# A change to a kernel

A Trainium2 kernel in raw Bass. Each change is traced through the code before it is run; then its result is given, and at the end why.

## The inputs

From the reference program:

~~~python
D_MODEL = 1024
BATCH = 1
SEQ = 512
DEPTH = 2
DEC_BATCH = 1
DEC_SEQ = 64
PAST_LEN = 1024
CHUNK = 64
N_PREV_CHUNKS = 8
N_BAND = N_PREV_CHUNKS + 1
BAND_ROWS = N_PREV_CHUNKS * CHUNK
D_MIX = D_MODEL
HEADS_A = 8
HEAD_DIM_A = 64
WIDTH_A = HEADS_A * HEAD_DIM_A
HEADS_R = 4
HEAD_DIM_R = 128
WIDTH_R = HEADS_R * HEAD_DIM_R
N_PROJ = 3 * WIDTH_A + 4 * WIDTH_R
REL_CLIP = 2 * CHUNK
D_FF = -(-8 * D_MODEL // (3 * 256)) * 256
ROPE_BASE = 10000.0
RMS_EPS = 1e-6
GN_EPS = 1e-5
NEG_INF = -1e30
kernel_name = "hybrid_band_attn_retention_stream_step"
_drawn_inputs = setup_inputs
def setup_inputs(seed: int = 0) -> dict:
    key = jax.random.key(seed)
    ks = jax.random.split(key, 16)
    a_rows = min(BAND_ROWS, PAST_LEN)
    nrm = lambda k, shape, s: jax.random.normal(k, shape, jnp.float32) * s
    return {
        "x_prompt": nrm(ks[0], (BATCH, SEQ, D_MODEL), 1.0),
        "x_sample": nrm(ks[1], (DEC_BATCH, DEC_SEQ, D_MODEL), 1.0),
        "cache_a_k": nrm(ks[2], (DEPTH, DEC_BATCH, a_rows, HEADS_A, HEAD_DIM_A), 1.0),
        "cache_a_v": nrm(ks[3], (DEPTH, DEC_BATCH, a_rows, HEADS_A, HEAD_DIM_A), 1.0),
        "state_ret": nrm(ks[4], (DEPTH, DEC_BATCH, HEADS_R, HEAD_DIM_R, HEAD_DIM_R), 0.5),
        "norm_mix": 1.0 + nrm(ks[5], (DEPTH, D_MODEL), 0.02),
        "w_in": nrm(ks[6], (DEPTH, D_MODEL, N_PROJ), D_MODEL ** -0.5),
        "q_norm": 1.0 + nrm(ks[7], (DEPTH, HEAD_DIM_A), 0.02),
        "k_norm": 1.0 + nrm(ks[8], (DEPTH, HEAD_DIM_A), 0.02),
        "rel_table": nrm(ks[9], (DEPTH, HEADS_A, 2 * REL_CLIP + 1), 0.1),
        "ret_norm": 1.0 + nrm(ks[10], (DEPTH, WIDTH_R), 0.02),
        "w_out": nrm(ks[11], (DEPTH, D_MIX, D_MODEL), D_MIX ** -0.5),
        "norm_ffn": 1.0 + nrm(ks[12], (DEPTH, D_MODEL), 0.02),
        "w_gate": nrm(ks[13], (DEPTH, D_MODEL, D_FF), D_MODEL ** -0.5),
        "w_up": nrm(ks[14], (DEPTH, D_MODEL, D_FF), D_MODEL ** -0.5),
        "w_down": nrm(ks[15], (DEPTH, D_FF, D_MODEL), D_FF ** -0.5),
    }
def setup_inputs(seed=0):
    import zlib
    import numpy as np
    out = dict(_drawn_inputs(seed))
    spreads = {}
    factors = {'q_norm': 8.0,
     'k_norm': 2.693,
     'rel_table': 4.834,
     'ret_norm': 4.476,
     'norm_ffn': 2.759,
     'cache_a_k': 8.0,
     'cache_a_v': 8.0}
    for name, (base, spread) in spreads.items():
        noise = np.random.default_rng([zlib.crc32(name.encode()), seed]).standard_normal(out[name].shape)
        drawn = base * np.exp(spread * noise) if base else spread * noise
        out[name] = __import__('jax').numpy.asarray(drawn.astype(out[name].dtype))
    for name, factor in factors.items():
        out[name] = (out[name] * factor).astype(out[name].dtype)
    return out
~~~

## The kernel

This version passes the check below. Parts that the changes do not touch are left out, as marked.

~~~python
import concourse.bass as bass
from concourse import mybir
from contextlib import ExitStack
F32 = mybir.dt.float32
F32R = mybir.dt.float32r
ALU = mybir.AluOpType
ACT = mybir.ActivationFunctionType
P = 128
DEPTH = 2
D = 1024
KD = D // P
SEQ, DEC = 512, 64
TOK = SEQ + DEC
HALF = TOK // 2
QT = SEQ // P
TT = QT + 1
HA, DA = 8, 64
HR, DR = 4, 128
WA, WR = HA * DA, HR * DR
CHUNK = 64
# ... lines 21 to 28 left out
RING = 2
STRIP = 5 * P
LINE = STRIP + P - 1
GAINS = 2 * KD + 2 + WR // P
EV = RING + KD
RMS_EPS, GN_EPS = 1e-6, 1e-5
MASKED = 1e30
C_ID = 0
# ... lines 37 to 39 left out
C_KDEC = C_QDEC + HR * DEC
# ... lines 41 to 43 left out
C_EPS = C_ONE + 1
# ... lines 45 to 47 left out
def tok(t):
    return slice(t * P, t * P + rows(t))
def rows(t):
    return P if t < QT else DEC
def backwards(ap, n):
    dims = [list(d) for d in ap.ap]
    step, count = dims[-1]
    assert count == n
    dims[-1] = [-step, n]
    return bass.AP(tensor=ap.tensor, offset=ap.offset + step * (n - 1), ap=dims)
def build(nc, x_prompt, x_sample, cache_k, cache_v, state_in, norm_mix, w_in, q_norm, k_norm, rel_table,
# ... lines 59 to 61 left out
    with ctx:
        ROW = TOK * 4
        base = (nc.sbuf_base + 31) // 32 * 32
        A_X = base
        A_MIX = A_X + KD * ROW
# ... lines 67 to 73 stand in the diff
        x = place("x", [P, KD, TOK], F32, A_X)
        mix = place("mix", [P, KD, 2, TOK], F32R, A_MIX)
        qk = place("qk", [P, 2 * WA // P, TOK], F32, A_SH)
# ... lines 77 to 82 stand in the diff
        A_T = A_SH + 24 * ROW
# ... lines 84 to 96 stand in the diff
        gate = qk[:, 4:8, :]
        kd_tok = place("kd_tok", [P, RING, TT, P], F32, A_SH)
        st_tmp = place("st_tmp", [P, 2, DR], F32, A_SH + 5120)
        st_swap = place("st_swap", [P, 2, DR], F32, A_SH + 6144)
        st_out = place("st_out", [P, RING, 2, DR], F32, A_SH + 7168)
# ... lines 102 to 107 left out
        w_hi = place("w_hi", [P, RING, FT, P], F32R, A_W + RING * UNIT)
        w_lo = place("w_lo", [P, RING, FT, P], F32R, A_W + 2 * RING * UNIT)
        def sb(name, shape, dt=F32):
            return ctx.enter_context(nc.sbuf_tensor(name, shape, dt))
        cst = sb("cst", [P, C_ALL])
# ... lines 113 to 132 stand in the diff
        gni = sb("gni", [P, TT])
        ps = ctx.enter_context(nc.psum_tensor("ps", [P, 8, 512], F32))
        def sem(name):
            return ctx.enter_context(nc.semaphore(name))
        raw_loaded = [sem(f"raw_loaded{s}") for s in range(RING)]
        hi_done, lo_done, w_used, evacuated = sem("hi_done"), sem("lo_done"), sem("w_used"), sem("evacuated")
        ident_in, const_in, gains_in, gains_ps, gains_set, gain_cur = (sem(n) for n in (
# ... lines 140 to 147 left out
        rope_rows = sem("rope_rows")
        qk_sq_hi, qk_sq_lo = sem("qk_sq_hi"), sem("qk_sq_lo")
        qk_stat, qk_root, qk_inv, qk_hi, qk_lo, qk_bcast, qk_normed = (sem(n) for n in (
            "qk_stat", "qk_root", "qk_inv", "qk_hi", "qk_lo", "qk_bcast", "qk_normed"))
        ret_ready, tok_ps, tok_evac, g_silu = (sem(n) for n in ("ret_ready", "tok_ps", "tok_evac", "g_silu"))
        ka_out, va_out = sem("ka_out"), sem("va_out")
        strip_loaded = [sem(f"strip_loaded{s}") for s in range(RING)]
        strip_masked = sem("strip_masked")
# ... lines 156 to 165 stand in the diff
            "kd_ps", "kd_evac", "r_ps", "decayed", "sv_done", "qd_ready"))
        bn_parts, bn_done, gn_root, gn_inv, gn_normed, or_ps, or_done, or_hi, or_lo = (sem(n) for n in (
            "bn_parts", "bn_done", "gn_root", "gn_inv", "gn_normed", "or_ps", "or_done", "or_hi", "or_lo"))
        st_ps, st_sum, st_swapped, st_done = (sem(n) for n in ("st_ps", "st_sum", "st_swapped", "st_done"))
        st_stored = [sem(f"st_stored{s}") for s in range(RING)]
        gate_silu, act_f, act_hi, act_lo = (sem(n) for n in ("gate_silu", "act_f", "act_hi", "act_lo"))
        passed = {e.engine: sem(f"passed_{i}") for i, e in enumerate((nc.gpsimd, nc.scalar, nc.vector, nc.tensor))}
        y_ps, y_out = sem("y_ps"), sem("y_out")
        y_copied = [sem(f"y_copied{i}") for i in range(2)]
        block = ctx.enter_context(nc.Block())
        ident = cst[:, C_ID:C_ID + P]
# ... lines 177 to 179 left out
        def halves(ap):
            return ap.rearrange("p (a b) -> p a b", a=2)
        def head_rows(h):
            return slice(DA * (h % 2), DA * (h % 2) + DA)
        def x_count(l, which):
            return U_LAYER * l + (RING if which == 0 else U_IN + EV)
        def wait_apart(eng, *waits):
            for semaphore, count in waits:
                eng.wait_ge(semaphore, count)
            eng.sem_inc(passed[eng.engine], 1)
# ... lines 190 to 218 stand in the diff
        def _(sp):
            sp.dma_start(cst[:, C_ID:C_ID + P], const[:, C_ID:C_ID + P]).then_inc(ident_in, 16)
            for s in range(2):
                c = slice(D // 2 * s, D // 2 * s + D // 2)
# ... lines 223 to 262 left out
            sp.wait_ge(ka_out, 32 * DEPTH)
            sp.wait_ge(va_out, 32 * DEPTH)
            for s in range(RING):
                sp.wait_ge(st_stored[s], 2 * 16 * HR // RING * DEPTH)
        @block.gpsimd
        def _(pool):
            pool.dma_start(work[0:DEPTH * HA, 2, 0:2 * REL + 1], rel_table.rearrange("l h r -> (l h) r")).then_inc(rel_in, 16)
            pool.wait_ge(line_made, 1)
# ... lines 271 to 288 stand in the diff
                    if p:
                        wait_apart(pool, (kct_ps, HA // 2 * l + p))
# ... lines 291 to 324 stand in the diff
                    wait_apart(pool, (st_done, HR * l + h + 1))
                    for i, dst in enumerate((ns_prompt, ns_sample)):
                        pool.dma_start(dst[l, 0, h], st_out[:, h % RING, i, :]).then_inc(st_stored[h % RING], 16)
        @block.scalar
        def _(eng):
# ... lines 330 to 363 left out
            with eng.Fori(0, DEPTH) as l:
# ... lines 365 to 377 left out
                for n in range(8):
# ... lines 379 to 382 left out
                    nc.scalar.activation(sq_hi[:, n, :], qk[:, n, :], ACT.Square).then_inc(qk_sq_hi, 1)
# ... lines 384 to 387 left out
                nc.scalar.activation(qk_root_col[:, 0:SEQ], ps[0:16, 6, :], ACT.Sqrt, scale=1.0 / DA,
                                     bias=cst[0:16, C_EPS:C_EPS + 1])
                nc.scalar.activation(qk_root_col[:, SEQ:TOK], ps[0:16, 7, 0:DEC], ACT.Sqrt, scale=1.0 / DA,
# ... lines 391 to 396 stand in the diff
                def half_unit(i):
                    if i % 2 == 0:
                        unit_hi(FIRST_HALF + i // 2 + 1)
                for i in range(PRE):
                    half_unit(i)
                    if i == 0:
                        for t in range(TT):
                            tok_copy(l, 0, va, t)
                for t in range(TT):
                    tok_copy(l, 1, vr, t)
                def cache_keys(p):
# ... lines 408 to 452 stand in the diff
                    nc.scalar.activation(mix[:, p, 0, :], q_rev[:, p, :], ACT.Copy).then_inc(ot_hi, 1)
                def ret_keys(h):
# ... lines 455 to 457 left out
                    for t in range(TT):
                        bank, c = (0, P * t) if t < QT else (1, 0)
                        last = nc.scalar.activation(kd_tok[0:rows(t), h % 2, t, :], ps[0:rows(t), bank, c:c + P], ACT.Copy,
                                                    scale=cst[0:rows(t), C_KDEC + HR * t + h:C_KDEC + HR * t + h + 1])
# ... lines 462 to 543 left out
        def _(dve):
# ... lines 545 to 596 left out
            with dve.Fori(0, DEPTH) as l:
# ... lines 598 to 610 left out
                for n in range(2):
# ... lines 612 to 618 stand in the diff
                last.then_inc(rope_rows, 1)
# ... lines 620 to 638 left out
                def half_unit(i):
                    n, half = FIRST_HALF + i // 2, i % 2
                    c = slice(HALF * half, HALF * half + HALF)
                    bank = ps[:, half_bank(i), 0:HALF]
                    if half == 0:
                        dve.wait_ge(half_ps, UNITS_H * l + n - FIRST_HALF + 1)
                    else:
                        projected(U_LAYER * l + n)
                    out = evacuated if half else half_out
                    if n < FIRST_HALF + 8:
                        if i >= 2:
                            dve.wait_ge(ret_ready, 16 * l + i - 1)
                        dst, H = qk_ret[:, n - FIRST_HALF, c], P // 2
                        nc.vector.tensor_tensor(dst, bank, rcos[:, c], ALU.mult)
                        nc.vector.tensor_tensor(vt[0:H, 0, c], bank[H:P, :], rsin[H:P, c], ALU.mult)
                        nc.vector.tensor_tensor(vt[H:P, 0, c], bank[0:H, :], rsin[0:H, c], ALU.mult).then_inc(out, 1)
                        dve.wait_ge(*(out, U_LAYER * l + n + EV + 1) if half else (out, UNITS_H * l + n - FIRST_HALF + 1))
                        nc.vector.tensor_tensor(dst, dst, vt[:, 0, c], ALU.add).then_inc(ret_ready, 1)
                    else:
                        j = n - FIRST_HALF - 8
                        if i == 16 + half:
                            dve.wait_ge(ret_ready, 16 * l + 16)
                        dst = vt[:, j, c] if j < 4 else gate[:, j - 4, c]
                        nc.vector.tensor_tensor(dst, bank, row_f[:, c], ALU.mult).then_inc(out, 1)
                    if half == 0:
                        unit_lo(n + 1)
                def qk_normalise(i):
# ... lines 666 to 669 left out
                    if j < 4:
# ... lines 671 to 673 left out
                        dst = backwards(q_rev[:, j, SEQ:TOK], DEC)
                    else:
                        nc.vector.scalar_tensor_tensor(src[0], src[0], g, ps[:, b, :], ALU.mult, ALU.mult)
                        dst = src[1]
                    nc.vector.scalar_tensor_tensor(dst, src[1], g, ps[:, b + 1, 0:DEC], ALU.mult, ALU.mult).then_inc(qk_normed, 1)
                dve.wait_ge(rope_rows, l + 1)
                for i in range(PRE):
                    if i == 0:
                        dve.wait_ge(tok_ps, 3 * TT * l + TT)
                    half_unit(i)
# ... lines 684 to 738 stand in the diff
                    c = SEQ - w if t < QT else SEQ - P
# ... lines 740 to 785 left out
                def states(h):
                    H = P // 2
# ... lines 788 to 898 left out
        def _(pe):
# ... lines 900 to 907 left out
            def unit(n, slot, nk, src, ready=None, bank=None, midway=None):
# ... lines 909 to 912 left out
                for k in range(nk):
# ... lines 914 to 916 left out
                        midway()
# ... lines 918 to 924 stand in the diff
                                            start=True, stop=True)
                last.then_inc(rms_stat, 1)
            def rms_spread(l, which):
                pe.wait_ge(rms_inv, 2 * l + which + 1)
                for t in range(TT):
                    r = rows(t)
                    dst = ps[:, 7, tok(t)] if t < QT else ps[:, 6, P:P + DEC]
# ... lines 932 to 962 left out
            with pe.Fori(0, DEPTH) as l:
# ... lines 964 to 989 left out
                def half_unit(i):
                    n, half = FIRST_HALF + i // 2, i % 2
                    if half == 0:
                        pe.wait_ge(lo_done, U_LAYER * l + n + RING + 1)
                    if i < 2:
                        pe.wait_ge(evacuated, U_LAYER * l + n - 2 + EV + 1)
                    elif half == 0:
                        pe.wait_ge(half_out, UNITS_H * l + n - FIRST_HALF)
                    else:
                        pe.wait_ge(evacuated, U_LAYER * l + n - 1 + EV + 1)
                    for k in range(KD):
                        for j, (w, part) in enumerate(PASSES):
                            last = nc.tensor.matmul(ps[:, half_bank(i), 0:HALF], w[:, n % 2, k, :],
                                                    mix[:, k, part, HALF * half:HALF * half + HALF],
                                                    start=k == 0 and j == 0, stop=k == KD - 1 and j == 2)
                    last.then_inc(w_used if half else half_ps, 1)
# ... lines 1006 to 1015 left out
                for i in range(PRE):
# ... lines 1017 to 1021 left out
                    elif i <= 4:
                        if i == 1:
                            pe.wait_ge(qk_lo, l + 1)
                            pe.wait_ge(tok_evac, 3 * TT * l + TT)
                        spread_roots(2 * i - 2)
                        spread_roots(2 * i - 1)
# ... lines 1028 to 1135 stand in the diff
                    if h:
                        pe.wait_ge(st_sum, HR * l + h)
                    for t in range(TT):
                        dst = ps[:, 0, tok(t)] if t < QT else ps[0:DEC, 1, 0:P]
                        last = nc.tensor.transpose(dst, qk_ret[:, 4 + h, tok(t)], ident)
# ... lines 1141 to 1184 left out
                def ret_out(h):
                    pe.wait_ge(gn_normed, HR * l + h + 1)
                    pe.wait_ge(st_sum, HR * l + h + 1)
                    for t in range(TT):
                        r = rows(t)
                        dst = ps[:, 0, tok(t)] if t < QT else ps[:, 1, 0:DEC]
                        last = nc.tensor.transpose(dst, o_tok[0:r, h % 2, t, :], ident[0:r, 0:r])
                    last.then_inc(or_ps, 1)
                pe.wait_ge(ret_ready, 16 * l + 16)
# ... lines 1194 to 1200 stand in the diff
                        half_unit(FIRST_R + AT_R.index(k))
# ... lines 1202 to 1205 left out
                    if k == 2:
                        pe.wait_ge(tok_evac, 3 * TT * l + 3 * TT)
# ... lines 1208 to 1283 left out
    scale = DR ** -0.5
# ... lines 1285 to 1304 left out
    return c.astype(np.float32), np.repeat(np.eye(16, dtype=np.float32), DA, axis=1), decay.astype(np.float32)
# ... lines 1306 to 1311 left out
    const, spread, decay = tables()
# ... lines 1313 to 1318 left out
    lines = nc.dram_tensor("bias_lines", (DEPTH * HA, 6 * P), F32, kind="Internal").ap()
# ... lines 1320 to 1322 left out
~~~

## The check

Each version is built for the chip and then run in the instruction-level simulator with its race detector on. The run must end, and the outputs must be finite and agree with the reference within bounds. A version can fail by a data race, a semaphore race, a deadlock, NaN or inf, wrong values, a read of memory that it has not written, or a refusal by the build. The simulator fills memory that was never written with NaN and refuses most reads of bytes that still belong to an earlier tile.

## Change 1, to the kernel above

~~~diff
--- before.py
+++ after.py
@@ -67,7 +67,8 @@
         A_SH = A_MIX + 2 * KD * ROW
         A_W = A_SH + 2 * KD * ROW + 2 * FT * ROW
         UNIT = FT * P * 4
-        A_MISC = A_W + 3 * RING * UNIT
+        A_ATT = A_W + 3 * RING * UNIT
+        A_MISC = A_ATT + 2 * RING * 2 * SEQ * 4
         def place(name, shape, dt, at):
             return nc.alloc_sbuf_tensor_at(name, shape, dt, offset=at)
         nc.alloc_sbuf_tensor("arena", [P, (A_MISC - base) // 4], F32)
@@ -77,6 +78,7 @@
         kc_tok = place("kc_tok", [P, QT, P], F32, A_SH)
         kc_t = place("kc_t", [P, SEQ], F32, A_SH + SEQ * 4)
         vc_tok = place("vc_tok", [P, RING, QT, P], F32, A_SH + 2 * SEQ * 4)
+        qbd = place("qbd", [P, RING, P], F32, A_SH + 2 * SEQ * 4 + RING * QT * P * 4)
         q_rev = place("q_rev", [P, WA // P, TOK], F32, A_SH + 8 * ROW)
         vt = place("vt", [P, 4, TOK], F32, A_SH + 12 * ROW)
         qk_ret = place("qk_ret", [P, 8, TOK], F32, A_SH + 16 * ROW)
@@ -84,13 +86,14 @@
         va = place("va", [P, TT, WA], F32, A_T)
         vr = place("vr", [P, TT, WR], F32, A_T + TT * WA * 4)
         qk_part = place("qk_part", [16, 2, TOK], F32R, A_T + TT * WA * 4)
+        spread = place("spread", [16, KD * P], F32, A_T)
         spread_r = place("spread_r", [16, KD * P], F32R, A_T + TT * WA * 4 + 2 * TOK * 4)
         sel_r = place("sel_r", [P, KD * 16], F32R, A_T + TT * WA * 4 + (2 * TOK + KD * P) * 4)
         assert 2 * TOK + KD * P + KD * 16 <= TT * WR
         sq_hi = place("sq_hi", [P, KD, TOK], F32R, A_SH + 8 * ROW)
         sq_lo = place("sq_lo", [P, KD, TOK], F32R, A_SH + 16 * ROW)
         A_S2 = A_T + 2 * TT * WA * 4
-        strip = place("strip", [P, RING, STRIP], F32, A_S2)
+        strip_even = place("strip_even", [P, 2, STRIP], F32, A_S2)
         dmask = place("dmask", [P, RING, SEQ], F32, A_S2 + RING * STRIP * 4)
         s_in = place("s_in", [P, HR, DR], F32, A_S2 + RING * STRIP * 4 + RING * SEQ * 4)
         assert A_S2 + RING * STRIP * 4 + RING * SEQ * 4 + HR * DR * 4 <= A_W
@@ -113,20 +116,23 @@
         row_f = sb("row_f", [P, TOK])
         rcos = sb("rcos", [P, TOK])
         rsin = sb("rsin", [P, TOK])
-        work = sb("work", [P, 3, TOK])
-        pt = sb("pt", [P, RING, SEQ])
-        o_tok = sb("o_tok", [P, RING, TT, P])
+        sc = place("sc", [P, RING, 2, SEQ], F32, A_ATT)
+        pt = place("pt", [P, RING, 2, SEQ], F32, A_ATT + RING * 2 * SEQ * 4)
+        work = place("work", [P, 3, TOK], F32, A_ATT)
+        o_tok = place("o_tok", [P, RING, TT, P], F32, A_ATT + RING * 2 * SEQ * 4)
+        sc_dec = sc.rearrange("p r a b -> p r (a b)")
+        strip_odd = sb("strip_odd", [P, 2, STRIP])
+        strips = (strip_even, strip_odd)
         qd = sb("qd", [P, RING, DEC])
-        spread = sb("spread", [16, KD * P])
         qk_root_col, qk_col = work[0:16, 1, :], work[0:16, 2, :]
-        gain_rows = pt[0:DEPTH * GAINS, 0, 0:P]
+        gain_rows = pt[0:DEPTH * GAINS, 0, 0, 0:P]
         gains = sb("gains", [P, DEPTH + 1, GAINS])
         gain = sb("gain", [P, GAINS])
         root = sb("root", [P, TT])
         inv = sb("inv", [P, TT])
-        least = sb("least", [P, 4])
-        sums = sb("sums", [P, RING, TT])
-        rsum = sb("rsum", [P, RING, TT])
+        least = sb("least", [P, RING, 2])
+        sums = sb("sums", [P, RING, 2])
+        rsum = sb("rsum", [P, RING, 2])
         bn = sb("bn", [P, TT, 6])
         mv = sb("mv", [P, TT, 2])
         gnr = sb("gnr", [P, TT])
@@ -156,10 +162,10 @@
         kc_loaded = sem("kc_loaded")
         vc_loaded = [sem(f"vc_loaded{s}") for s in range(RING)]
         kct_ps, kct_evac = sem("kct_ps"), sem("kct_evac")
-        s_ps, biased, exped, pt_ps, pt_dve, pt_act, pv_done = (sem(n) for n in (
-            "s_ps", "biased", "exped", "pt_ps", "pt_dve", "pt_act", "pv_done"))
-        sums_inv, o_normed, ot_ps, ot_out, ot_hi, ot_lo = (sem(n) for n in (
-            "sums_inv", "o_normed", "ot_ps", "ot_out", "ot_hi", "ot_lo"))
+        s_ps, biased, exped, sums_inv, p_scaled, pt_ps, pt_out, pv_done = (sem(n) for n in (
+            "s_ps", "biased", "exped", "sums_inv", "p_scaled", "pt_ps", "pt_out", "pv_done"))
+        qbd_zero, qbd_ready, spread_in_sb = sem("qbd_zero"), sem("qbd_ready"), sem("spread_in_sb")
+        ot_out, ot_hi, ot_lo = sem("ot_out"), sem("ot_hi"), sem("ot_lo")
         dmask_loaded = [sem(f"dmask_loaded{s}") for s in range(RING)]
         state_loaded = sem("state_loaded")
         kd_ps, kd_evac, r_ps, decayed, sv_done, qd_ready = (sem(n) for n in (
@@ -190,29 +196,21 @@
         FIRST_OUT = U_IN
         FIRST_FFN = U_IN + U_OUT
         DOWN = 2 * FT
-        ITEMS_A = [(h, t) for h in range(HA) for t in range(TT)]
+        PAIRS = HA // 2
+        ITEMS_A = [(p, t) for p in range(PAIRS) for t in range(TT)]
         ITEMS_R = [(h, t) for h in range(HR) for t in range(TT)]
         NA, NR = len(ITEMS_A), len(ITEMS_R)
-        STEPS_A = NA + 4
+        STEPS_A = NA + 2
         FIRST_HALF = 3 * WA // P
         UNITS_H = U_IN - FIRST_HALF
         PRE = 6
-        AT_A = [2] + [k for k in range(1, NA + 1) if k % TT in (0, TT - 1)] + [NA + 2]
+        AT_A = [k for k in range(STEPS_A) if k % TT != QT - 1]
         AT_R = [k for k in range(1, NR + 1) if k % TT in (0, TT - 1)]
         FIRST_R = PRE + len(AT_A)
         assert FIRST_R + len(AT_R) == 2 * UNITS_H and FIRST_R == 2 * (UNITS_H - HR)
         NORM_ORDER = [j + 4 * i for j in range(4) for i in range(2)]
         def tok_bank(group, t):
             return 4 + t % (4 if group < 2 else 3)
-        def by_act(k):
-            return ITEMS_A[k][1] >= QT - 1
-        def pt_out(l, k):
-            n = sum(by_act(j) == by_act(k) for j in range(k + 1))
-            total = sum(by_act(j) == by_act(k) for j in range(NA))
-            return (pt_act if by_act(k) else pt_dve, total * l + n)
-        def head_before(k):
-            h, i = divmod(k - 3, TT)
-            return h - 1 if i == 0 and 1 <= h <= HA else None
         def half_bank(i):
             return i % 2 if i < FIRST_R else 6 + i % 2
         @block.sync
@@ -271,18 +269,18 @@
             pool.dma_start(lines[:, 0:LINE], work[0:DEPTH * HA].rearrange("p a b -> p (a b)")[:, 0:LINE]).then_inc(line_out, 16)
             pool.wait_ge(raw_loaded[0], 16)
             pool.dma_start(cst[:, P:C_ALL], const[:, P:C_ALL]).then_inc(const_in, 16)
-            pool.dma_start(spread[:], spread_in).then_inc(const_in, 16)
             pool.wait_ge(line_out, 16)
             with pool.Fori(0, DEPTH) as l:
-                def load_strip(h):
-                    if h >= RING:
-                        wait_apart(pool, (biased, NA * l + TT * (h - RING + 1)))
-                    window = lines[bass.ds(l * HA + h, 1), 0:STRIP]
-                    src = bass.AP(tensor=window.tensor, offset=window.offset, ap=[[1, P], [1, STRIP]])
-                    pool.dma_start(strip[:, h % RING, :], src).then_inc(strip_loaded[h % RING], 16)
-                def mask_strip(h):
-                    wait_apart(pool, (strip_loaded[h % RING], 16 * (HA // RING) * l + 16 * (h // RING + 1)))
-                    nc.gpsimd.memset(strip[CHUNK:P, h % RING, STRIP - CHUNK:STRIP], MASKED).then_inc(strip_masked, 1)
+                def load_strips(p):
+                    if p >= RING:
+                        wait_apart(pool, (biased, NA * l + TT * (p - RING + 1)))
+                    for hh in range(2):
+                        window = lines[bass.ds(l * HA + 2 * p + hh, 1), 0:STRIP]
+                        src = bass.AP(tensor=window.tensor, offset=window.offset, ap=[[1, P], [1, STRIP]])
+                        pool.dma_start(strips[p % 2][:, hh, :], src).then_inc(strip_loaded[p % 2], 16)
+                def mask_strips(p):
+                    wait_apart(pool, (strip_loaded[p % 2], 32 * (PAIRS // RING) * l + 32 * (p // RING + 1)))
+                    nc.gpsimd.memset(strips[p % 2][CHUNK:P, :, STRIP - CHUNK:STRIP], MASKED).then_inc(strip_masked, 1)
                 def cache_of(src, p):
                     return src[l, 0, :, 2 * p:2 * p + 2, :].rearrange("(t p) h d -> p t (h d)", p=P)
                 def load_cached_keys(p):
@@ -291,34 +289,36 @@
                     pool.dma_start(kc_tok[:], cache_of(cache_k, p)).then_inc(kc_loaded, 16)
                 def load_cached_values(p):
                     if p >= RING:
-                        wait_apart(pool, (pv_done, NA * l + 2 * TT * (p - RING + 1)))
+                        wait_apart(pool, (pv_done, NA * l + TT * (p - RING + 1)))
                     pool.dma_start(vc_tok[:, p % RING, :, :], cache_of(cache_v, p)).then_inc(vc_loaded[p % RING], 16)
                 def load_mask(h):
                     if h >= RING:
                         wait_apart(pool, (decayed, NR * l + TT * (h - RING + 1)))
                     pool.dma_start(dmask[:, h % RING, :], decay[h]).then_inc(dmask_loaded[h % RING], 16)
                 wait_apart(pool, (w_used, U_LAYER * l + RING + 1))
+                pool.dma_start(spread[:], spread_in).then_inc(spread_in_sb, 16)
+                for p in range(RING):
+                    load_strips(p)
                 for h in range(RING):
-                    load_strip(h)
                     load_mask(h)
                 pool.dma_start(s_in[:], state_in[l, 0].rearrange("h d e -> d h e")).then_inc(state_loaded, 16)
-                for h in range(RING):
-                    mask_strip(h)
+                for p in range(RING):
+                    mask_strips(p)
                 wait_apart(pool, (qk_normed, 8 * l + 8))
                 load_cached_keys(0)
                 for p in range(RING):
                     load_cached_values(p)
+                nc.gpsimd.memset(qbd[0:DA, :, DA:P], 0.0)
+                nc.gpsimd.memset(qbd[DA:P, :, 0:DA], 0.0).then_inc(qbd_zero, 1)
                 wait_apart(pool, (tok_evac, 3 * TT * l + 2 * TT))
                 pool.dma_start(nk_prompt[l, 0].rearrange("(t p) h d -> p t (h d)", p=P), vr[:, 0:QT, :]).then_inc(ka_out, 16)
                 pool.dma_start(nk_sample[l, 0].rearrange("p h d -> p (h d)"), vr[0:DEC, QT, :]).then_inc(ka_out, 16)
                 load_cached_keys(1)
-                for h in range(RING, HA):
-                    load_strip(h)
-                    mask_strip(h)
-                    p = h // 2 + 1
-                    if h % 2 and p < HA // 2:
-                        load_cached_keys(p)
-                        load_cached_values(p)
+                for p in range(RING, PAIRS):
+                    load_strips(p)
+                    mask_strips(p)
+                    load_cached_values(p)
+                    load_cached_keys(p)
                 for h in range(HR):
                     if h + RING < HR:
                         load_mask(h + RING)
@@ -391,6 +391,7 @@
                                      bias=cst[0:16, C_EPS:C_EPS + 1]).then_inc(qk_root, 1)
                 unit_hi(11)
                 unit_hi(12)
+                eng.wait_ge(spread_in_sb, 16 * l + 16)
                 nc.scalar.activation(spread_r[:], spread[:], ACT.Copy)
                 eng.wait_ge(qk_inv, l + 1)
                 nc.scalar.activation(qk_part[:, 0, :], qk_col, ACT.Copy).then_inc(qk_hi, 1)
@@ -408,45 +409,51 @@
                     eng.wait_ge(kct_ps, HA // 2 * l + p + 1)
                     nc.scalar.activation(kc_t[:], ps[:, 6, :], ACT.Copy).then_inc(kct_evac, 1)
                 def attn_out(p):
-                    eng.wait_ge(ot_ps, HA // 2 * l + p + 1)
+                    eng.wait_ge(pv_done, NA * l + TT * (p + 1))
                     nc.scalar.activation(q_rev[:, p, 0:SEQ].rearrange("p (t q) -> p t q", t=QT),
-                                         backwards(ps[:, 7, :].rearrange("p (t q) -> p t q", t=QT), P), ACT.Copy)
-                    nc.scalar.activation(q_rev[:, p, SEQ:TOK], backwards(ps[:, 2, 0:DEC], DEC), ACT.Copy).then_inc(ot_out, 1)
+                                         backwards(ps[:, 6, :].rearrange("p (t q) -> p t q", t=QT), P), ACT.Copy)
+                    nc.scalar.activation(q_rev[:, p, SEQ:TOK], backwards(ps[:, 1, HALF:HALF + DEC], DEC), ACT.Copy).then_inc(ot_out, 1)
                 def probs_out(k):
-                    h, t = ITEMS_A[k]
+                    p, t = ITEMS_A[k]
                     eng.wait_ge(pt_ps, NA * l + k + 1)
-                    eng.wait_ge(pv_done, NA * l + k - 1)
+                    if k >= 2:
+                        eng.wait_ge(pv_done, NA * l + k - 1)
                     if t < QT:
-                        nc.scalar.activation(pt[:, k % 2, :], ps[:, 4 + k % 2, :], ACT.Copy).then_inc(pt_act, 1)
+                        w = P * (t + 1)
+                        nc.scalar.activation(pt[:, k % 2, :, 0:w], ps[:, 4:6, 0:w], ACT.Copy).then_inc(pt_out, 1)
                     else:
-                        c = QT * DEC
-                        nc.scalar.activation(pt[:, k % 2, 0:c], ps[:, 4 + k % 2, 0:c], ACT.Copy)
-                        nc.scalar.activation(pt[0:DEC, k % 2, c:c + DEC], ps[0:DEC, 4 + k % 2, c:c + DEC],
-                                             ACT.Copy).then_inc(pt_act, 1)
+                        nc.scalar.activation(pt[:, k % 2, 0, :], ps[:, 4, :], ACT.Copy)
+                        nc.scalar.activation(pt[0:DEC, k % 2, 1, 0:P], ps[0:DEC, 5, 0:P], ACT.Copy).then_inc(pt_out, 1)
                 def exponentials(k):
-                    h, t = ITEMS_A[k]
-                    r, w = rows(t), P * (t + 1) if t < QT else TOK
-                    if k >= 2 * TT:
-                        eng.wait_ge(sums_inv, HA * l + h - 1)
+                    p, t = ITEMS_A[k]
                     eng.wait_ge(biased, NA * l + k + 1)
-                    nc.scalar.activation(work[0:r, k % 3, 0:w], work[0:r, k % 3, 0:w], ACT.Exp, scale=-1.0,
-                                         bias=least[0:r, k % 4:k % 4 + 1],
-                                         accum_out=sums[0:r, h % 2, t:t + 1]).then_inc(exped, 1)
+                    if k >= 2:
+                        eng.wait_ge(sums_inv, NA * l + k - 1)
+                    if t < QT:
+                        for hh in range(2):
+                            e = sc[:, k % 2, hh, 0:P * (t + 1)]
+                            last = nc.scalar.activation(e, e, ACT.Exp, scale=-1.0, bias=least[:, k % 2, hh:hh + 1],
+                                                        accum_out=sums[:, k % 2, hh:hh + 1])
+                    else:
+                        e = sc_dec[:, k % 2, 0:TOK]
+                        last = nc.scalar.activation(e, e, ACT.Exp, scale=-1.0, bias=least[:, k % 2, 0:1],
+                                                    accum_out=sums[:, k % 2, 0:1])
+                    last.then_inc(exped, 1)
                 for k in range(STEPS_A):
-                    if k < NA and head_before(k - 1) in range(1, HA, 2):
-                        attn_out(head_before(k - 1) // 2)
-                    if k % (2 * TT) == 1 and k < NA:
-                        cache_keys(k // (2 * TT))
-                    if 0 <= k - 2 < NA and by_act(k - 2):
-                        probs_out(k - 2)
+                    if k >= TT + 2 and (k - 2) % TT == 0:
+                        attn_out((k - 2) // TT - 1)
                     if k < NA:
                         exponentials(k)
+                    if k % TT == 2 and k < NA:
+                        cache_keys(k // TT)
+                    if 1 <= k <= NA:
+                        probs_out(k - 1)
                     if k in AT_A:
                         half_unit(PRE + AT_A.index(k))
+                attn_out(PAIRS - 1)
                 eng.wait_ge(ka_out, 32 * l + 32)
                 for t in range(3):
                     tok_copy(l, 2, vr, t)
-                attn_out(HA // 2 - 1)
                 def attn_hi(p):
                     eng.wait_ge(w_used, U_LAYER * l + U_IN + RING)
                     eng.wait_ge(ot_out, HA // 2 * l + p + 1)
@@ -612,7 +619,7 @@
                     scaled(U_LAYER * l + n, n % 2, qk[:, n, :])
                 projected(U_LAYER * l + 2)
                 nc.vector.tensor_tensor(halves(qk[:, 2, :]), ps[:, 4:6, 0:HALF], halves(row_f[:]), ALU.mult).then_inc(evacuated, 1)
-                dve.wait_ge(const_in, 32)
+                dve.wait_ge(const_in, 16)
                 for dst, table in ((rcos, cos), (rsin, sin)):
                     nc.vector.tensor_tensor(dst[:, 0:SEQ], row_f[:, 0:SEQ], table, ALU.mult)
                     last = nc.vector.tensor_tensor(dst[:, SEQ:TOK], row_f[:, SEQ:TOK], table[:, 0:DEC], ALU.mult)
@@ -684,55 +691,58 @@
                     if 1 <= i <= 4:
                         qk_normalise(2 * i - 2)
                         qk_normalise(2 * i - 1)
+                def decode_queries(p):
+                    if p == 0:
+                        dve.wait_ge(qbd_zero, l + 1)
+                        dve.wait_ge(qk_normed, 8 * l + 8)
+                    if p >= RING:
+                        dve.wait_ge(s_ps, NA * l + TT * (p - RING + 1))
+                    nc.vector.tensor_copy(qbd[0:DA, p % 2, 0:DA], q_rev[0:DA, p, SEQ:TOK])
+                    nc.vector.tensor_copy(qbd[DA:P, p % 2, DA:P], q_rev[DA:P, p, SEQ:TOK]).then_inc(qbd_ready, 1)
                 def add_bias(k):
-                    h, t = ITEMS_A[k]
-                    r, w = rows(t), P * (t + 1) if t < QT else TOK
+                    p, t = ITEMS_A[k]
                     waits = [(s_ps, NA * l + k + 1)]
                     if t == 0:
-                        waits.append((strip_masked, HA * l + h + 1))
-                    if k >= 3:
-                        waits.append((pt_ps, NA * l + k - 2))
+                        waits.append((strip_masked, PAIRS * l + p + 1))
+                    if k >= 2:
+                        waits.append((pt_ps, NA * l + k - 1))
                     wait_apart(dve, *waits)
-                    if t < QT:
-                        src, bias = ps[:, 2 + t % 2, 0:w], strip[:, h % RING, STRIP - w:STRIP]
-                        dst = work[:, k % 3, 0:w]
-                    else:
-                        src, bias = ps[0:r, 2:4, 0:HALF], halves(strip[P - DEC:P, h % RING, 0:TOK])
-                        dst = halves(work[0:r, k % 3, :])
-                    nc.vector.tensor_tensor_reduce(out=dst, in0=src, in1=bias, scale=1.0, scalar=3e38, op0=ALU.add,
-                                                   op1=ALU.min, accum_out=least[0:r, k % 4:k % 4 + 1]).then_inc(biased, 1)
-                def probs_out(k):
-                    h, t = ITEMS_A[k]
-                    dve.wait_ge(pt_ps, NA * l + k + 1)
-                    if k >= 2:
-                        dve.wait_ge(pv_done, NA * l + k - 1)
-                    nc.vector.tensor_copy(pt[:, k % 2, 0:P * (t + 1)], ps[:, 4 + k % 2, 0:P * (t + 1)]).then_inc(pt_dve, 1)
-                def head_normalise(h):
-                    dve.wait_ge(exped, NA * l + TT * (h + 1))
-                    nc.vector.reciprocal(rsum[:, h % 2, 0:QT], sums[:, h % 2, 0:QT])
-                    nc.vector.reciprocal(rsum[0:DEC, h % 2, QT:TT], sums[0:DEC, h % 2, QT:TT]).then_inc(sums_inv, 1)
-                    dve.wait_ge(sums_inv, HA * l + h + 1)
-                    dve.wait_ge(pv_done, NA * l + TT * (h + 1))
-                    p, c = h // 2, DA * (h % 2)
-                    if p >= RING:
-                        dve.wait_ge(ot_ps, HA // 2 * l + p - 1)
-                    nc.vector.tensor_tensor(o_tok[:, p % 2, 0:QT, c:c + DA],
-                                            ps[:, 6 + h % 2, 0:QT * DA].rearrange("p (t d) -> p t d", t=QT),
-                                            rsum[:, h % 2, 0:QT].unsqueeze(2).to_broadcast([P, QT, DA]), ALU.mult)
-                    nc.vector.tensor_scalar(o_tok[0:DEC, p % 2, QT, c:c + DA], ps[0:DEC, 6 + h % 2, QT * DA:TT * DA],
-                                            rsum[0:DEC, h % 2, QT:TT], None, ALU.mult).then_inc(o_normed, 1)
+                    strip = strips[p % 2]
+                    for hh in range(2):
+                        if t < QT:
+                            r, w = slice(0, P), P * (t + 1)
+                            src, bias, dst = ps[:, 2 + hh, 0:w], strip[:, hh, STRIP - w:STRIP], sc[:, k % 2, hh, 0:w]
+                            c = hh
+                        else:
+                            r = head_rows(hh)
+                            src, bias = ps[r, 2:4, 0:HALF], halves(strip[P - DEC:P, hh, 0:TOK])
+                            dst = halves(sc_dec[r, k % 2, 0:TOK])
+                            c = 0
+                        last = nc.vector.tensor_tensor_reduce(out=dst, in0=src, in1=bias, scale=1.0, scalar=3e38, op0=ALU.add,
+                                                              op1=ALU.min, accum_out=least[r, k % 2, c:c + 1])
+                    last.then_inc(biased, 1)
+                def scale_probs(k):
+                    p, t = ITEMS_A[k]
+                    n = 2 if t < QT else 1
+                    dve.wait_ge(exped, NA * l + k + 1)
+                    nc.vector.reciprocal(rsum[:, k % 2, 0:n], sums[:, k % 2, 0:n]).then_inc(sums_inv, 1)
+                    dve.wait_ge(sums_inv, NA * l + k + 1)
+                    for hh in range(n):
+                        e = sc[:, k % 2, hh, 0:P * (t + 1)] if t < QT else sc_dec[:, k % 2, 0:TOK]
+                        last = nc.vector.tensor_scalar(e, e, rsum[:, k % 2, hh:hh + 1], None, ALU.mult)
+                    last.then_inc(p_scaled, 1)
                 def attn_lo(p):
                     dve.wait_ge(ot_hi, HA // 2 * l + p + 1)
                     nc.vector.tensor_tensor(mix[:, p, 1, :], q_rev[:, p, :], mix[:, p, 0, :].bitcast(F32), ALU.subtract).then_inc(ot_lo, 1)
-                for k in range(STEPS_A):
-                    if head_before(k) is not None:
-                        head_normalise(head_before(k))
+                for k in range(STEPS_A + 1):
                     if k < NA:
                         add_bias(k)
-                    if 0 <= k - 2 < NA and not by_act(k - 2):
-                        probs_out(k - 2)
-                    if k in AT_A:
-                        half_unit(PRE + AT_A.index(k))
+                    if k - 1 in AT_A:
+                        half_unit(PRE + AT_A.index(k - 1))
+                    if k % TT == 1 and k < NA:
+                        decode_queries(k // TT)
+                    if k < NA:
+                        scale_probs(k)
                 def mask_scores(k):
                     h, t = ITEMS_R[k]
                     r, w = rows(t), P * (t + 1) if t < QT else DEC
@@ -918,7 +928,7 @@
                     last = passes(bank, slot, k, nk, src)
                 last.then_inc(w_used, 1)
             def rms_sums(l, which, sq):
-                pe.wait_ge(const_in, 32)
+                pe.wait_ge(const_in, 16)
                 pe.wait_ge(sq_sum, (KD - 1) * (2 * l + which + 1))
                 for t in range(TT):
                     last = nc.tensor.matmul(ps[0:rows(t), 6, t:t + 1], sq[:, 0, tok(t)], cst[:, C_ONE:C_ONE + 1],
@@ -1028,108 +1038,86 @@
                 pe.wait_ge(qk_normed, 8 * l + 8)
                 to_tokens(l, 1, qk[:, 4:8, :])
                 def cache_keys(p):
-                    pe.wait_ge(kc_loaded, 16 * (HA // 2) * l + 16 * (p + 1))
+                    pe.wait_ge(kc_loaded, 16 * PAIRS * l + 16 * (p + 1))
                     if p:
-                        pe.wait_ge(s_ps, NA * l + 2 * TT * p)
-                        pe.wait_ge(o_normed, HA * l + 2 * p - 1)
-                    else:
-                        pe.wait_ge(tok_evac, 3 * TT * l + 2 * TT)
+                        pe.wait_ge(s_ps, NA * l + TT * p)
+                        pe.wait_ge(kct_evac, PAIRS * l + p)
                     for t in range(QT):
-                        last = nc.tensor.transpose(ps[:, 6, P * t:P * t + P], kc_tok[:, t, :], ident)
+                        last = nc.tensor.transpose(ps[:, 7, P * t:P * t + P], kc_tok[:, t, :], ident)
                     last.then_inc(kct_ps, 1)
                 def scores(k):
-                    h, t = ITEMS_A[k]
-                    hr = head_rows(h)
-                    q, keys = q_rev[hr, h // 2, tok(t)], qk[hr, 4 + h // 2, :]
-                    waits = []
-                    if t in (0, QT) and k:
-                        waits.append((biased, NA * l + k))
-                    elif k >= 2:
-                        waits.append((biased, NA * l + k - 1))
-                    if t == QT and h % 2 == 0:
-                        waits.append((kct_evac, HA // 2 * l + h // 2 + 1))
-                        if h:
-                            waits.append((ot_out, HA // 2 * l + h // 2))
+                    p, t = ITEMS_A[k]
+                    keys = qk[:, 4 + p, :]
+                    waits = [(biased, NA * l + k)] if k else []
                     if t < QT:
                         for semaphore, count in waits:
                             pe.wait_ge(semaphore, count)
-                        nc.tensor.matmul(ps[:, 2 + t % 2, 0:P * (t + 1)], q, keys[:, 0:P * (t + 1)],
-                                         start=True, stop=True).then_inc(s_ps, 1)
+                        for hh in range(2):
+                            hr = head_rows(hh)
+                            last = nc.tensor.matmul(ps[:, 2 + hh, 0:P * (t + 1)], q_rev[hr, p, tok(t)], keys[hr, 0:P * (t + 1)],
+                                                    start=True, stop=True)
                     else:
+                        waits.append((kct_evac, PAIRS * l + p + 1))
+                        waits.append((qbd_ready, PAIRS * l + p + 1))
                         wait_apart(pe, *waits)
-                        cached = kc_t[hr, :]
-                        nc.tensor.matmul(ps[0:DEC, 2, 0:HALF], q, cached[:, 0:HALF], start=True, stop=True)
-                        nc.tensor.matmul(ps[0:DEC, 3, 0:SEQ - HALF], q, cached[:, HALF:SEQ], start=True, stop=True)
-                        nc.tensor.matmul(ps[0:DEC, 3, SEQ - HALF:HALF], q, keys[:, SEQ:TOK],
-                                         start=True, stop=True).then_inc(s_ps, 1)
+                        q = qbd[:, p % 2, :]
+                        nc.tensor.matmul(ps[:, 2, 0:HALF], q, kc_t[:, 0:HALF], start=True, stop=True)
+                        nc.tensor.matmul(ps[:, 3, 0:SEQ - HALF], q, kc_t[:, HALF:SEQ], start=True, stop=True)
+                        last = nc.tensor.matmul(ps[:, 3, SEQ - HALF:HALF], q, keys[:, SEQ:TOK], start=True, stop=True)
+                    last.then_inc(s_ps, 1)
                 def probs(k):
-                    h, t = ITEMS_A[k]
-                    waits = [(exped, NA * l + k + 1)]
-                    if k >= 2:
-                        waits.append(pt_out(l, k - 2))
+                    p, t = ITEMS_A[k]
+                    waits = [(p_scaled, NA * l + k + 1)]
+                    if k:
+                        waits.append((pt_out, NA * l + k))
                     wait_apart(pe, *waits)
-                    b, src = 4 + k % 2, work[:, k % 3, :]
+                    if t < QT:
+                        for hh in range(2):
+                            for s in range(t + 1):
+                                last = nc.tensor.transpose(ps[:, 4 + hh, P * s:P * s + P], sc[:, k % 2, hh, P * s:P * s + P], ident)
+                    else:
+                        for s in range(QT):
+                            nc.tensor.transpose(ps[:, 4, P * s:P * s + P], sc_dec[:, k % 2, P * s:P * s + P], ident)
+                        last = nc.tensor.transpose(ps[0:DEC, 5, 0:P], sc_dec[:, k % 2, SEQ:TOK], ident)
+                    last.then_inc(pt_ps, 1)
+                def values(k):
+                    p, t = ITEMS_A[k]
+                    waits = [(pt_out, NA * l + k + 1)]
+                    if t == 0 and p:
+                        waits.append((ot_out, PAIRS * l + p))
+                    if t == QT:
+                        waits.append((vc_loaded[p % RING], 16 * (PAIRS // RING) * l + 16 * (p // RING + 1)))
+                    wait_apart(pe, *waits)
                     if t < QT:
                         for s in range(t + 1):
-                            last = nc.tensor.transpose(ps[:, b, P * s:P * s + P], src[:, P * s:P * s + P], ident)
+                            for hh in range(2):
+                                last = nc.tensor.matmul(ps[head_rows(hh), 6, tok(t)], va[:, s, DA * (2 * p + hh):DA * (2 * p + hh) + DA],
+                                                        pt[:, k % 2, hh, P * s:P * s + P], start=s == 0, stop=s == t)
                     else:
-                        idr = ident[0:DEC, 0:DEC]
                         for s in range(QT):
-                            nc.tensor.transpose(ps[:, b, DEC * s:DEC * s + DEC], src[0:DEC, P * s:P * s + P], idr)
-                        last = nc.tensor.transpose(ps[0:DEC, b, QT * DEC:TT * DEC], src[0:DEC, SEQ:TOK], idr)
-                    last.then_inc(pt_ps, 1)
-                def values(k):
-                    h, t = ITEMS_A[k]
-                    b, c, src = 6 + h % 2, DA * h, pt[:, k % 2, :]
-                    pe.wait_ge(*pt_out(l, k))
-                    if t == 0 and h >= 2:
-                        pe.wait_ge(o_normed, HA * l + h - 1)
-                    if t == 0 and h % 2 == 0:
-                        pe.wait_ge(kct_evac, HA // 2 * l + h // 2 + 1)
-                    if t == 0 and h % 2 and h > 1:
-                        pe.wait_ge(ot_out, HA // 2 * l + h // 2)
-                    if t < QT:
-                        for s in range(t + 1):
-                            last = nc.tensor.matmul(ps[:, b, DA * t:DA * t + DA], src[:, P * s:P * s + P], va[:, s, c:c + DA],
-                                                    start=s == 0, stop=s == t)
-                    else:
-                        p = h // 2
-                        pe.wait_ge(vc_loaded[p % RING], 16 * (HA // 2 // RING) * l + 16 * (p // RING + 1))
-                        vc = vc_tok[:, p % RING, :, :]
-                        out = ps[0:DEC, b, QT * DA:TT * DA]
-                        for s in range(QT):
-                            nc.tensor.matmul(out, src[:, DEC * s:DEC * s + DEC], vc[:, s, DA * (h % 2):DA * (h % 2) + DA],
-                                             start=s == 0, stop=False)
-                        last = nc.tensor.matmul(out, src[0:DEC, QT * DEC:TT * DEC], va[0:DEC, QT, c:c + DA],
-                                                start=False, stop=True)
+                            for hh in range(2):
+                                nc.tensor.matmul(ps[head_rows(hh), 1, HALF:HALF + DEC], vc_tok[:, p % RING, s, DA * hh:DA * hh + DA],
+                                                 pt[:, k % 2, 0, P * s + DA * hh:P * s + DA * hh + DA], start=s == 0, stop=False)
+                        for hh in range(2):
+                            last = nc.tensor.matmul(ps[head_rows(hh), 1, HALF:HALF + DEC], va[0:DEC, QT, DA * (2 * p + hh):DA * (2 * p + hh) + DA],
+                                                    pt[0:DEC, k % 2, 1, DA * hh:DA * hh + DA], start=False, stop=True)
                     last.then_inc(pv_done, 1)
-                def pair_out(p):
-                    pe.wait_ge(o_normed, HA * l + 2 * p + 2)
-                    pe.wait_ge(biased, NA * l + min(2 * TT * (p + 1) + QT - 1, NA))
-                    for t in range(TT):
-                        r = rows(t)
-                        dst = ps[:, 7, tok(t)] if t < QT else ps[:, 2, 0:DEC]
-                        last = nc.tensor.transpose(dst, o_tok[0:r, p % 2, t, :], ident[0:r, 0:r])
-                    last.then_inc(ot_ps, 1)
                 pe.wait_ge(evacuated, U_LAYER * l + FIRST_HALF + EV)
+                pe.wait_ge(tok_evac, 3 * TT * l + 2 * TT)
                 for k in range(STEPS_A):
+                    if k < NA:
+                        scores(k)
                     if k in AT_A:
                         half_unit(PRE + AT_A.index(k))
-                    if k < NA:
-                        scores(k)
-                    if k % (2 * TT) == 1 and k < NA:
-                        cache_keys(k // (2 * TT))
-                    if 0 <= k - 2 < NA:
-                        probs(k - 2)
-                    if 0 <= k - 3 < NA:
-                        values(k - 3)
-                    if k < NA and head_before(k) in range(1, HA, 2):
-                        pair_out(head_before(k) // 2)
+                    if k % TT == 2 and k < NA:
+                        cache_keys(k // TT)
+                    if 1 <= k <= NA:
+                        probs(k - 1)
+                    if k >= 2:
+                        values(k - 2)
                 pe.wait_ge(evacuated, U_LAYER * l + U_IN - HR + EV)
-                pe.wait_ge(*pt_out(l, NA - 1))
-                pe.wait_ge(o_normed, HA * l + HA - 1)
+                pe.wait_ge(ot_out, PAIRS * l + PAIRS)
                 to_tokens(l, 2, vt, range(3))
-                pair_out(HA // 2 - 1)
                 def ret_keys(h):
                     if h >= 2:
                         pe.wait_ge(or_done, HR * l + h - 1)
@@ -1194,7 +1182,6 @@
                 pe.wait_ge(state_loaded, 16 * l + 16)
                 ret_keys(0)
                 to_tokens(l, 2, vt, range(3, TT))
-                pe.wait_ge(ot_out, HA // 2 * l + HA // 2)
                 for k in range(NR + 2):
                     h, i = k // TT, k % TT
                     if k in AT_R:
~~~

### Trace

1. Hunks in order.
   - Space: `A_ATT` adds 16384 bytes; `qbd` and `spread` go into the arena; `strip_even` takes the old strip bytes, `strip_odd` is new; `sc`/`work` and `pt`/`o_tok` are overlaid.
   - Scalars: `least`, `sums`, `rsum` become `[P, RING, 2]`.
   - Semaphores: adds `p_scaled`, `pt_out`, `qbd_zero`, `qbd_ready`, `spread_in_sb`; removes `pt_dve`, `pt_act`, `o_normed`, `ot_ps`.
   - Schedule: items become (pair, t), NA = 20, STEPS_A = 22, new `AT_A`; `const_in` target is 16.
   - Pool: strips per pair, `qbd` memsets.
   - Scalar: `attn_out` reads banks 6 and 1; `probs_out` reads 4 and 5; `exponentials` uses `sc`.
   - Vector: `decode_queries`, `add_bias` (banks 2, 3), `scale_probs`; half units one step later.
   - Tensor: `cache_keys` moves to bank 7, scores to 2 and 3, probs to 4 and 5, values to 6 and to bank 1 columns 288:352; `pair_out` is removed.

2. Space. Removed tensors: `work` 6912, `pt` 4096, `o_tok` 5120, `spread` 4096, together 20224. Added: 16384 + 5120 = 21504. With 48 bytes saved in `sums` and `rsum`, growth is 1232 bytes. `C_ALL` and `FT` are left out, so the total cannot be formed. `qbd` starts at A_SH + 4096 + 4096 = A_SH + 8192 and ends at A_SH + 9216 = four ROWs, just before `qk[:, 4:8]`. `strip_even` is 5120 bytes, equal to `RING * STRIP * 4`. The layout closes where it is visible.

3. Schedule. `k % 5 != 3` over 0..21 drops 3, 8, 13, 18, leaving 18 entries. FIRST_R = 24 = 2 * (16 - 4), and `AT_R` has 8, so the assert `FIRST_R + len(AT_R) == 2 * UNITS_H` holds at 32.

4. `const_in`: can 32 still be needed? The second increment was the `spread` DMA, now on `spread_in_sb`. The waits shown were lowered to 16, and scalar waits `spread_in_sb, 16 * l + 16` before the copy. Closed for the shown lines.

5. Strips. Each pair raises `strip_loaded[p % 2]` by 32; two pairs per slot per layer give 64 l, and the mask waits 64 l + 32 * (p // 2 + 1). Pair 2 reloads only after `biased` reaches 20 l + 5, all of pair 0. Both DMAs must be complete before the count reaches its full value, so a shared semaphore is sound here.

6. Ring of `sc`. `add_bias(2)` writes slot 0 after `pt_ps` reaches 1, which is probs(0) done. `exponentials(2)` waits `sums_inv` 1. Is `rsum` slot 0 still in use? `scale_probs(0)` precedes `scale_probs(2)` on the same engine, and `p_scaled` was needed by probs(0). The `least` slot is protected too: `add_bias(2)` needs probs(0), hence exponentials(0). Closed.

7. Decode queries. The `qbd` off-diagonal memsets raise `qbd_zero`, vector waits l + 1, and tensor waits `qbd_ready` 4 l + p + 1. Slot reuse at p = 2 waits `s_ps` 20 l + 5, after scores(4). Scores for t = 4 use all 128 rows of `qbd` and `kc_t`. Closed, provided `kc_t` holds the cached keys.

8. Who fills `kc_t`? Tensor now runs `nc.tensor.transpose(ps[:, 7, P * t:P * t + P], kc_tok[:, t, :], ident)` and raises `kct_ps`. Scalar's `cache_keys(p)` waits `kct_ps`, then runs the unchanged line `nc.scalar.activation(kc_t[:], ps[:, 6, :], ACT.Copy).then_inc(kct_evac, 1)`. Writer and reader now name different banks. No scalar line shown in that helper reads bank 7. The copy takes whatever bank 6 holds.

9. What else touches bank 6 then? For pair 0, tensor step 2 is scores(2), half unit 8, cache_keys(0), probs(1), values(0). `values(0)` writes `ps[head_rows(hh), 6, tok(0)]`, columns 0:128, on all partitions. Its only wait is `pt_out` 20 l + 1.
   Scalar's order is: step 1 ends in `probs_out(0)`, which raises `pt_out` to 1; step 2 is `exponentials(2)`, `cache_keys(0)` reading bank 6, then `probs_out(1)`.
   So the count that frees `values(0)` is raised before the bank 6 read is issued. Could probs(1) supply the order? It waits `p_scaled` 2 and `pt_out` 1, both resting on scalar work up to exponentials(1) and probs_out(0). Not closed: read and write of bank 6 columns 0:128 are unordered.
   In the other direction, scalar needs only `kct_ps` 1 and `biased` 3, neither of which follows values(0).

10. Middle trip, pair 1. Scalar step 7 is `attn_out(0)`, `exponentials(7)`, `cache_keys(1)` reading bank 6, `probs_out(6)`. Tensor step 7 ends in `values(5)`, writing bank 6 after `pt_out` 6 and `ot_out` 1. Both are reached before `cache_keys(1)`. The same race repeats; pairs 2 and 3 match at steps 12 and 17. Even without the race, `kc_t` would hold earlier contents, and decode scores would be wrong.

11. Bank 1 is shared by odd half units (columns 0:288) and decode outputs (288:352). At step 6 tensor runs half unit 11 then values(4). Vector evacuates 11 at its step 7, after `add_bias(7)`, whose `s_ps` 8 follows values(4) in tensor's order. Matmuls complete in program order, so PE against vector closes there. The next bank 1 half unit, 13, follows values(5), which waited on `ot_out`.
    Scalar's `attn_out(0)` read and vector's half unit 11 read have no ordering. The Trainium skill, PSUM page, counts two engines on one bank and quadrant at once as a collision, reads included.

12. Last trip of that pattern. Tensor step 21 is half unit 23 (bank 1), then values(19), writing bank 1. Vector step 22 has no `add_bias`, so half unit 23 is read as soon as `projected` passes. `values(19)` waits only `pt_out` and `vc_loaded`. Nothing orders vector's read of bank 1 against that write: the protection of step 11 is missing on the last trip. The columns are disjoint but the bank and quadrants are the same, which that page says must be guarded by bank × quadrant rather than by address.

13. Deadlock? Tensor scores(4) needs `kct_evac` 1, which scalar raises at step 2 after exponentials(2). That needs add_bias(2), needing scores(2) and probs(0); all precede. `values(5)` needs `ot_out` 1, raised after `pv_done` 5 from values(4) at step 6. Tensor's step 22 equivalent waits `ot_out` 4, raised by the last `attn_out`. No cycle appears.

14. Uninitialised reads? Bank 6 was written by `to_tokens`, whose `tok_bank(1, 2)` is 6, and `tok_evac` guards it, so the misdirected copy finds finite old data rather than unwritten data.

15. Ranking. The earliest fault is the bank 6 copy in the first layer, pair 0: a missed rename makes scalar read the bank that `values(0)` writes, overlapping in bytes and with no semaphore between them. Bank 1 on the last trip is a second conflict, later. Wrong decode values would follow if neither were reported, but they show only at the final comparison. The forecast is a data race.

Verdict before the run: it fails with a data race (chance of passing: 3 in 100).

### Result

The version failed with a data race.

~~~text
RaceCondition: Single-core race (core 0)
WRITE(va_59) without proper synchronization with prior op READ(spread_62) which is Activation instruction #66, but this WRITE is only synchronized with Activation instructions through #65.
Prior Instruction I-730 : ACT Activation wait:S[spread_in_sb]>=R[Activation_tmp_727] out=[dt.float32r@spread_r_63_set:[[1024, 16], [1, 1024]]] in=[dt.float32@spread_62_set:[[1024, 16], [1, 1024]], 0, 1, 0] func=ActivationFunctionType.Copy 
Current Instruction I-741 : ACT Activation wait:S[tok_ps]>=R[Activation_tmp_738] out=[dt.float32@va_59_set:[[2560, 128], [1, 512]]] in=[dt.float32@ps_set+2048:[[4096, 128], [1, 512]], 0, 1, 0] func=ActivationFunctionType.Copy  update:S[tok_evac]++1
~~~

## Trying a fix

The write of `va` (I-741, in `tok_copy(l, 0, va, t)`) is not ordered after Activation instruction #66 (I-730), which copies `spread` into `spread_r`. The change placed `spread` at `A_T`, under `va`, so its 4096 bytes lie below the first two 2048-byte token tiles. I-741 waits only on `tok_ps`, and that orders it after Activation instructions through #65. Issue order on one engine is not completion. The repair needs a completed Activation instruction at or after #66: the next one printed writes `qk_part` and raises `qk_hi` once per layer. Waiting for it keeps the overlay.

Steps 8 to 10 of the trace found another fault: Tensor transposes cached keys into bank 7 and Scalar copies bank 6. That bank is mended as well.

~~~diff
--- before.py
+++ after.py
@@ -402,4 +402,5 @@
                     half_unit(i)
                     if i == 0:
+                        eng.wait_ge(qk_hi, l + 1)
                         for t in range(TT):
                             tok_copy(l, 0, va, t)
@@ -408,5 +409,5 @@
                 def cache_keys(p):
                     eng.wait_ge(kct_ps, HA // 2 * l + p + 1)
-                    nc.scalar.activation(kc_t[:], ps[:, 6, :], ACT.Copy).then_inc(kct_evac, 1)
+                    nc.scalar.activation(kc_t[:], ps[:, 7, :], ACT.Copy).then_inc(kct_evac, 1)
                 def attn_out(p):
                     eng.wait_ge(pv_done, NA * l + TT * (p + 1))
~~~

`qk_hi` reaches `l + 1` only after the `spread` copy, and its producer is already issued, so the wait cannot deadlock. Bank 7 now matches the transposes; `kct_evac` guards its reuse, and bank 6 is left to `values`. No space is added. The remaining risks are left-out users of the overlaid `work`, `pt` and `A_T` bytes, and bank 1 on the last trip, where the columns are disjoint but a chip collision stays possible. Chance of passing: 72 in 100.

The patched version failed with a data race.

~~~text
PsumBankConflict: PSUM bank conflict (core 0): DVE READ(ps) and the earlier Activation READ(ps) both use PSUM bank 1, partitions 0-31, and nothing orders them: the earlier instruction is Activation instruction #106 and engine DVE is only synchronized with Activation instructions through #103. Two engines may not access one 2048-byte PSUM bank within the same 32-partition quadrant at the same time, reads included and whether or not their bytes overlap (here partitions 0-127 on Activation and 0-127 on DVE): the bank is one single-ported RAM per partition and the hardware does not arbitrate. On trn2 the NEFF runs to completion and NRT reports TRAINIUM_NC_ERROR_TYPE_PSUM_COLLISION (NRT_EXEC_COMPLETED_WITH_ERR, code 1004), a colliding read can return corrupted data and a colliding Activation or DVE write is mostly dropped; measured for every pairing of a PE write, an Activation read or write and a DVE read or write in one block, clean across quadrants and across banks. Order the two with a semaphore wait, or put them on different banks. (neuron-cc's scheduler fences such pairs, in a pass 
~~~

### A second try, on top of the first

The first try's cause was right: its fault is gone, and another that it hid now shows. The message, cut at its end, sets a DVE read of bank 1 against Activation instruction #106, also a read of bank 1, while DVE is synchronized only through #103. This matches step 11 of the trace: `attn_out(p)` reads columns 288:352 and `half_unit` reads columns 0:288, likely `attn_out(0)` against half unit 11. Both reads follow Tensor's work, yet neither waits for the other. The change set this off by putting decode outputs into bank 1; step 12 has the same sharing, Tensor against Vector.

A repair must order or part them. Bank 7 parts both cases: in this loop only Tensor and Scalar use it, `kct_evac` precedes the decode values, and the next key transposes need one `ot_out` wait.

~~~diff
--- before.py
+++ after.py
@@ -414,5 +414,5 @@
                     nc.scalar.activation(q_rev[:, p, 0:SEQ].rearrange("p (t q) -> p t q", t=QT),
                                          backwards(ps[:, 6, :].rearrange("p (t q) -> p t q", t=QT), P), ACT.Copy)
-                    nc.scalar.activation(q_rev[:, p, SEQ:TOK], backwards(ps[:, 1, HALF:HALF + DEC], DEC), ACT.Copy).then_inc(ot_out, 1)
+                    nc.scalar.activation(q_rev[:, p, SEQ:TOK], backwards(ps[:, 7, 0:DEC], DEC), ACT.Copy).then_inc(ot_out, 1)
                 def probs_out(k):
                     p, t = ITEMS_A[k]
@@ -1044,4 +1044,5 @@
                         pe.wait_ge(s_ps, NA * l + TT * p)
                         pe.wait_ge(kct_evac, PAIRS * l + p)
+                        pe.wait_ge(ot_out, PAIRS * l + p)
                     for t in range(QT):
                         last = nc.tensor.transpose(ps[:, 7, P * t:P * t + P], kc_tok[:, t, :], ident)
@@ -1098,8 +1099,8 @@
                         for s in range(QT):
                             for hh in range(2):
-                                nc.tensor.matmul(ps[head_rows(hh), 1, HALF:HALF + DEC], vc_tok[:, p % RING, s, DA * hh:DA * hh + DA],
+                                nc.tensor.matmul(ps[head_rows(hh), 7, 0:DEC], vc_tok[:, p % RING, s, DA * hh:DA * hh + DA],
                                                  pt[:, k % 2, 0, P * s + DA * hh:P * s + DA * hh + DA], start=s == 0, stop=False)
                         for hh in range(2):
-                            last = nc.tensor.matmul(ps[head_rows(hh), 1, HALF:HALF + DEC], va[0:DEC, QT, DA * (2 * p + hh):DA * (2 * p + hh) + DA],
+                            last = nc.tensor.matmul(ps[head_rows(hh), 7, 0:DEC], va[0:DEC, QT, DA * (2 * p + hh):DA * (2 * p + hh) + DA],
                                                     pt[0:DEC, k % 2, 1, DA * hh:DA * hh + DA], start=False, stop=True)
                     last.then_inc(pv_done, 1)
~~~

In the attention loop bank 1 is left to Tensor and Vector, bank 7 to Tensor and Scalar. Decode values of pair p come after `scores` waited `kct_evac`. Scalar runs `attn_out(p)` at step 5p + 7 after values from Tensor's step 5p + 6, so the new wait closes no cycle. The later half units in bank 7 follow `ot_out` at 4l + 4. The remaining risk is a left-out retention line that uses the overlaid bytes. Chance of passing: 77 in 100.

The patched version passed the check.

The run confirms the three patched places together: the `qk_hi` wait, keys copied from bank 7, decode outputs moved there. None was tested alone, and the patched version was not run on a chip. The faults are cured. Given up: `cache_keys` for later pairs waits for `ot_out` before its transposes. "`attn_out(p)` at step 5p + 7" holds for pairs 0 to 2; pair 3 runs after the loop.

## Why change 1 failed

Two rules decide. By the first message, issue order on Activation does not order overlapping accesses; before the change, `spread` was its own `sb` tensor. By the second, two engines' reads of one PSUM bank and quadrant need order; before, the attention loop put no decode output in bank 1.

The first pair's harm on a chip is unclear: the Trainium skill's PSUM page calls ScalarE's queue strict FIFO, so the `qk_hi` wait may only satisfy the check. The second pair can collide there.

The trace in hindsight. The forecast of a data race was right, but its first cause was wrong: the bank 6 copy, not `spread` over `va`. Step 2 counts bytes and concludes "The layout closes where it is visible"; it misses that `spread` and `va` both start at `A_T`, an overlay that needs an order in time. Step 4 checked only the load of `spread`, never the read before the `va` write. Step 9 leaves out the `sums_inv` 1 that `exponentials(2)` also waits for; `biased` 3 already follows it, so the conclusion stands. Step 15, "The earliest fault is the bank 6 copy", is false: the `va` write comes in the `PRE` loop, before it. That step also ranks bank 1 by the last trip alone, while the second run reported a pair of reads, as in the last paragraph of step 11. The bank 6 mismatch stands in the code, but no run reported it, since the first try mended it. The Tensor against Vector conflict of step 12 was not reported either; in the patched version the decode outputs use bank 7, so both uses of bank 1 are parted.

To carry over. When a change moves a buffer that had its own space onto bytes shared with another, list the last reads and writes of one and the first writes of the other, and find an order between them by completion semaphores, direct or through other engines, or within one engine by an explicit drain, even when both run on one engine other than TensorE. For PSUM, accesses by two different engines need such an order by bank and quadrant, reads included, even where the columns are disjoint.
